# A change to a kernel

A Trainium2 kernel in raw Bass. Each change is traced through the code before it is run; then its result is given, and at the end why.

## The inputs

From the reference program:

~~~python
D_MODEL = 1024
BATCH = 1
SEQ = 256
DEPTH = 2
N_MIXERS = 2
MLA_HEADS = 8
MLA_Q_RANK = 384
MLA_KV_RANK = 256
MLA_NOPE_DIM = 128
MLA_ROPE_DIM = 64
MLA_V_DIM = 128
ROPE_THETA = 10000.0
MOBA_HEADS = 8
MOBA_HEAD_DIM = D_MODEL // MOBA_HEADS
MOBA_BLOCK = 256
MOBA_TOP_K = 3
REL_BUCKETS = 32
REL_MAX_DISTANCE = 1024
D_FF = 4 * D_MODEL
Q_BLOCK = 128
RMS_EPS = 1e-6
N_MLA_LAYERS = (DEPTH + 1) // 2
N_MOBA_LAYERS = DEPTH // 2
DEPTH_2 = 1
GRID_W = 64
CTX_LEN = 256
EPS = 1e-6
NA_HEADS = 8
HEAD_DIM = 64
NA_WIDTH = NA_HEADS * HEAD_DIM
NA_ROWS = 8
NA_COLS = 16
SSD_HEADS = 8
SSD_HEAD_DIM = 64
SSD_WIDTH = SSD_HEADS * SSD_HEAD_DIM
SSD_GROUPS = 2
SSD_STATE = 128
SSD_CONV = 3
SSD_CHUNK = 128
GN = SSD_GROUPS * SSD_STATE
XBC_WIDTH = SSD_WIDTH + 2 * GN
MIX_WIDTH = NA_WIDTH + SSD_WIDTH
IN_WIDTH = 3 * NA_WIDTH + SSD_WIDTH + XBC_WIDTH + 2 * SSD_HEADS
D_FF_2 = 2816
FFN_CONV = 3
_drawn_inputs = setup_inputs
def setup_inputs(seed=0):
    out = dict(first_inputs(seed))
    for name, value in second_inputs(seed + 1).items():
        if name != "x":
            out[name + "_2"] = value
    return out
def setup_inputs(seed=0):
    import zlib
    import numpy as np
    out = dict(_drawn_inputs(seed))
    spreads = {}
    factors = {'mla_q_a_norm': 5.154,
     'mla_kv_a_norm': 3.461,
     'mla_q_nope_norm': 5.835,
     'mla_q_rope_norm': 8.0,
     'mla_k_nope_norm': 7.248,
     'mla_k_rope_norm': 8.0,
     'moba_q_norm': 8.0,
     'moba_k_norm': 8.0,
     'ctx_2': 5.284,
     'ada_b_2': 4.563,
     'norm1_w_2': 3.671,
     'rpb_2': 8.0,
     'ssd_conv_b_2': 57.518,
     'a_log_2': 3.469,
     'ssd_d_2': 64.0,
     'ssd_norm_w_2': 5.502,
     'norm2_w_2': 3.37,
     'ffn_conv_b_2': 35.345}
    for name, (base, spread) in spreads.items():
        noise = np.random.default_rng([zlib.crc32(name.encode()), seed]).standard_normal(out[name].shape)
        drawn = base * np.exp(spread * noise) if base else spread * noise
        out[name] = __import__('jax').numpy.asarray(drawn.astype(out[name].dtype))
    for name, factor in factors.items():
        out[name] = (out[name] * factor).astype(out[name].dtype)
    return out
~~~

## The kernel

This version passes the check below. Parts that the changes do not touch are left out, as marked.

~~~python
import math
from contextlib import ExitStack
import numpy as np
import concourse.bass as bass
from concourse import mybir
F32 = mybir.dt.float32
F32R = mybir.dt.float32r
I32 = mybir.dt.int32
ALU = mybir.AluOpType
ACT = mybir.ActivationFunctionType
AX = mybir.AxisListType
P = 128
T = 256
D = 1024
# ... lines 15 to 20 left out
NA = 512
# ... lines 22 to 36 left out
        out[name] = at
        at += n
    out[None] = at
    return out
# ... lines 41 to 48 stand in the diff
        seq += [(0, s + 1)] if s + 1 < steps else []
        seq.append((1, s))
    return seq
SMALL = [("t5a", 6), ("h0", 4), ("t5b", 18), ("cT", 3), ("kpe", 1), ("qn", 4), ("qp", 2), ("kn", 4), ("att0", 24), ("m0", 4), ("d0", 4),
         ("h1", 4), ("q1", 4), ("k1", 4), ("att1", 24), ("m1", 4), ("d1", 4), ("hx", 4), ("dtrow", 1),
         ("cum", 1), ("cumcol", 1), ("later", 1), ("xsrow", 5), ("state", 2), ("cb", 2),
         ("nq", 2), ("nk", 2), ("na", 32), ("seg", 8), ("yoff", 4), ("yT", 2), ("m2", 4), ("d2", 4)]
def plan():
# ... lines 57 to 62 left out
    for name, n, units, group in GEMMS:
# ... lines 64 to 82 left out
        unit += units
        if name == "mlp0":
            first_unit["ada0"] = unit
            unit += 3
# ... lines 87 to 93 stand in the diff
MLPS = {"mlp0": "d0", "mlp1": "d1"}
GC, GU, RELEASED, SU = plan()
ROOTS = [(0, 2), (2, 8), (8, 40), (40, 48), (48, 56), (0, 2), (0, 2), (8, 40), (0, 2), (0, 2), (0, 2), (0, 2), (0, 2), (0, 2)]
HI0 = dict(h0=0, cT=4, m0=7, h1=11, m1=15, hc=19, hx=23, yT=27, m2=29)
LO = dict(h0=4, m0=8, h1=28, m1=32, hc=52, hx=56, m2=60)
# ... lines 99 to 104 stand in the diff
        seq.append(("P", h))
        if h + 3 < H:
            seq.append(("S", h + 3))
        seq.append(("O", h))
# ... lines 109 to 128 left out
def program(nc, weights, x_in, ctx_in, cols_in, rows_in, consts_in, select_in, pos_col_in, t5_pos_in, t5_cols_in, rpb_in, gates_dram,
            final_dram, t5_dram, out):
    with ExitStack() as stack:
# ... lines 132 to 146 left out
        stat = sbuf("stat", [P, 384])
# ... lines 148 to 174 left out
        xn = view(work, 4096, 2, D)
# ... lines 176 to 193 left out
        nv = view(arena, 2048, 2, NA)
        ncv = view(arena, 3072, 2, NA)
# ... lines 196 to 227 left out
        def act_pair(which, k, a, n):
            return tuple(acts[:, which, p, k * T + a:k * T + a + n] for p in range(2))
# ... lines 230 to 236 left out
        gemm_ready, down_used = sem("gemm_ready"), sem("chunk_used")
# ... lines 238 to 240 left out
        act_hi, act_lo = sem("activation_hi_ready"), sem("activation_lo_ready")
# ... lines 242 to 250 left out
        x_normed = [sem(f"x_normed{t}") for t in range(2)]
# ... lines 252 to 267 left out
        def gbank(u):
            return ps[u % 4]
        def sbank(u):
            return ps[4 + u % 4]
        def gemm_out(eng, u, i=None):
            eng.wait_ge(gemm_ready, u + 1 if i is None else 4 * i + (u + 1))
        def gemm_gone(eng, u):
            eng.wait_ge(gemm_free[u % 4], u // 4 + 1)
# ... lines 276 to 294 left out
        def released(eng, c, i=None, per=0):
            kind, value = RELEASED[c]
            semaphore = {"gemm": gemm_ready, "down": down_used, "small": small_ready}[kind]
# ... lines 298 to 303 left out
        CHUNKS = GC["glu"] + KF2
        def quarters_of(n):
            return att[:, 2048 + 512 * n:2560 + 512 * n].rearrange("p (a b) -> p a b", a=4)
        def place(name, n):
            return (4 * (n // 2), n % 2) if name in RAW else (4 * (n % 2), n // 2)
        def tokens_of(which, part_, k, t):
            return acts[:, which, part_, :].rearrange("p (k n) -> p k n", n=T)[:, k:k + 4, t * P:(t + 1) * P]
        block = stack.enter_context(nc.Block())
        @block.sync
        def _(sp):
# ... lines 314 to 340 left out
            for j in range(3):
                load("mlp1", j)
            sp.wait_ge(gemm_ready, GU["mlp1"])
            sp.dma_start(ctx, ctx_in).then_inc(ctx_in_sb, 16)
# ... lines 345 to 351 stand in the diff
            small_out(sp, SU["nk"] + 1)
            sp.dma_start(select, select_in).then_inc(select_in_sb, 16)
            load("out", 2)
            load("out", 3)
            load("glu", 0)
            load("glu", 1)
            sp.wait_ge(gemm_ready, GU["out"])
# ... lines 359 to 367 left out
            load("glu", 2)
            load_down(1)
            load("glu", 3)
            with sp.Fori(0, 4) as i:
                for step in range(2, 6):
                    load_down(step, i)
                    load("glu", step + 2, i, 4)
            load_down(18)
            load("glu", 20)
            load_down(19)
            load("glu", 21)
            load_down(20)
            load_down(21)
            for t in range(2):
                sp.wait_ge(out_ready, t + 1)
                sp.dma_start(out[:, t, :], xn[:, t, :]).then_inc(stored, 16)
            sp.wait_ge(stored, 32)
        @block.gpsimd
        def _(pool):
# ... lines 387 to 397 left out
            pool.wait_ge(act_lo, LO["m0"])
# ... lines 399 to 425 left out
        def _(pe):
# ... lines 427 to 429 left out
            def gemm_start(u, i=None):
                if u >= 4:
                    pe.wait_ge(gemm_free[u % 4], u // 4 if i is None else i + u // 4)
            def weights_in(c, i=None, pitch=0):
                pe.wait_ge(lo_ready, c + 1 if i is None else pitch * i + (c + 1))
            def slot(c, kts, width):
                return tuple(split[:, c % 2, p, 0:kts * width].rearrange("p (k n) -> p k n", k=kts) for p in range(2))
            def product(out_, a, b, first, last):
                pe.matmul(out_, a[0], b[0], start=first, stop=False)
                pe.matmul(out_, a[0], b[1], start=False, stop=False)
                return pe.matmul(out_, a[1], b[0], start=False, stop=last)
            def flip(u, pieces, large=False):
                (gemm_start if large else small_start)(u)
                for at, src in pieces:
                    k, m = src.shape[0], src.shape[1]
                    ins = pe.transpose((gbank if large else sbank)(u)[0:m, at:at + k], src, ident[0:k, 0:k])
                ins.then_inc(gemm_ready if large else small_ready, 1)
            def rows_to_cols(name, norm=0):
                for t in range(2):
                    if norm:
                        pe.wait_ge(x_normed[t], norm)
# ... lines 451 to 459 left out
            def rows_units(c, u, kts, width, piece, lhs, group=1, i=None, pitch=0, between=None):
                pieces = range(0, width, piece)
                for g in range(group):
                    weights_in(c + g, i, pitch)
                    w = slot(c + g, kts, width)
                    for m, a in enumerate(pieces):
                        for t in range(len(lhs)):
# ... lines 467 to 473 left out
                            if g == group - 1:
                                ins.then_inc(gemm_ready, 1)
                    if g < group - 1:
                        ins.then_inc(down_used, 1)
# ... lines 478 to 486 left out
            def rows_gemm(name, chunks, kts, width, piece, lhs, group=1):
                per = len(lhs) * (width // piece)
                for j in range(0, chunks, group):
                    rows_units(GC[name] + j, GU[name] + per * (j // group), kts, width, piece, lhs, group)
            def rows_of(which, kts=0):
                return [lambda k, t=t: act_pair(which, kts + k, t * P, P) for t in range(2)]
            def cols_unit(c, u, feats, which, i=None, pitch=0, start_=True):
# ... lines 494 to 499 left out
                ins.then_inc(gemm_ready, 1)
            def first_up(c, u, name):
                w = slot(c, KD, 256)
                gemm_start(u)
                for k0 in (0, 4):
                    pe.wait_ge(act_lo, LO[name] - 2 + k0 // 2)
# ... lines 506 to 509 left out
                ins.then_inc(gemm_ready, 1)
            def mlp(name, norm, steps, tiles, turns, after=None, then=None):
# ... lines 512 to 519 left out
                def down(n, s, i=None):
                    weights_in(c0 + n, i, 8)
                    pe.wait_ge(act_lo, LO0[name] + s + 1 if i is None else 4 * i + (LO0[name] + s + 1))
# ... lines 523 to 536 left out
                    if i is not None or s < steps - 1:
                        ins.then_inc(down_used, 1)
# ... lines 539 to 580 left out
            pe.wait_ge(act_lo, LO["h0"])
# ... lines 582 to 591 left out
            rows_gemm("mla_uq", 4, 3, 384, 384, rows_of(1))
            rows_gemm("mla_ukv", 2, 2, 1024, 512, rows_of(1, 3))
# ... lines 594 to 599 left out
            for n in range(2):
                flip(SU["qp"] + n, [(T * a + P * t, xn[:, t, (2 * n + a) * P:(2 * n + a + 1) * P])
# ... lines 602 to 621 left out
            def modulation(layer, n):
                u = GU[f"ada{layer}"]
                if n == 29:
# ... lines 625 to 627 left out
                    gemm_start(u)
                    m = 0
                    for chunk in ((6, 7, 8, 9) if layer else (0, 1, 2, 3, 12, 13, 14, 15)):
                        for f in range(4):
                            ins = pe.matmul(gbank(u)[:, m:m + 1], part[:, chunk, f * P:(f + 1) * P],
                                            const("ones", 0, 1), start=True, stop=True)
                            m += 1
                    ins.then_inc(gemm_ready, 1)
                    for g, chunk in enumerate((10, 11) if layer else (4, 5)):
                        gemm_start(u + 1 + g)
                        pe.matmul(gbank(u + 1 + g)[:, :], const("ones"), part[:, chunk, :], start=True, stop=True)\
                            .then_inc(gemm_ready, 1)
            mlp("mlp0", "m0", 16, 2, 3, lambda n: modulation(0, n), "h1")
            pe.wait_ge(act_lo, LO["h1"] - 2)
            with pe.Fori(0, 3) as i:
                for j in range(2):
                    rows_units(GC["qkv"] + 2 * j, GU["qkv"] + 2 * j, 4, 512, 512, rows_of(0), 2, i, 4,
                               between=lambda: pe.wait_ge(act_lo, LO["h1"]))
# ... lines 646 to 660 left out
            def modulation_and_context(n):
                modulation(1, n)
                if n == 30:
                    pe.wait_ge(normed, 4)
                    for t in range(2):
                        for half in range(2):
# ... lines 667 to 674 stand in the diff
            gemm_start(u)
            w = slot(c, KD, 16)
            for n in range(2):
                for k in range(KD):
                    ins = product(gbank(u)[0:16, T * n:T * n + T], tuple(p[:, k, :] for p in w),
                                  act_pair(n, k, 0, T), k == 0, k == KD - 1)
            ins.then_inc(gemm_ready, 1)
            for j in range(2):
                weights_in(GC["xs"] + j)
                for f in range(2):
                    cols_unit(GC["xs"] + j, GU["xs"] + 2 * j + f, (f, f), (0, 1))
                if j == 0:
                    gemm_gone(pe, GU["dt"])
# ... lines 688 to 692 left out
            weights_in(GC["bc"])
            for f in range(2):
                cols_unit(GC["bc"], GU["bc"] + f, (f, f), (0, 1))
            weights_in(GC["bc"] + 1)
            for f in range(2):
                cols_unit(GC["bc"] + 1, GU["bc"] + 2 + f, (f,), (0,))
            rows_gemm("q", 2, 4, 512, 512, both[:2], 2)
            for j in range(2):
                c, u = GC["k"] + j, GU["k"] + 3 * j
# ... lines 702 to 708 stand in the diff
            small_start(u)
            b = sbank(u)
            pe.matmul(b[0:16, 0:T], dA(0), const("upto"), start=True, stop=False)
            pe.matmul(b[0:16, P:T], dA(1), const("upto", 0, P), start=False, stop=True)
# ... lines 713 to 762 left out
            for u in (GU["k"] + 2, GU["k"] + 5):
                gemm_gone(pe, u)
            for u in range(GU["v"], GU["v"] + 4):
                gemm_gone(pe, u)
            for kind, i in seq_w:
# ... lines 768 to 778 left out
                else:
# ... lines 780 to 783 left out
                    if i % 2 == 0:
                        gemm_start(u)
                    pt = view(att, 2048 + 1024 * (i % 2), 4, T)
                    for k in range(4):
                        val = (nv if k < 2 else ncv)[:, k % 2, i * 64:(i + 1) * 64]
                        ins = pe.matmul(gbank(u)[a:a + 64, 0:T], val, pt[:, k, :], start=k == 0, stop=k == 3)
                    if i % 2:
                        ins.then_inc(gemm_ready, 1)
# ... lines 792 to 804 left out
            for u in (yu, yu + 1):
                gemm_start(u)
            for h in range(H):
                pe.wait_ge(w_mat, h + 1)
                wm = Wm[:, h % 2, :]
                for t, parts in enumerate(([(0, 0), (384, 0), (512, 1)], [(128, 0), (256, 1), (640, 1)])):
# ... lines 811 to 813 left out
                    if h == H - 1:
                        ins.then_inc(gemm_ready, 1)
# ... lines 816 to 839 left out
            pe.wait_ge(act_lo, LO["m2"])
# ... lines 841 to 844 left out
            def down(s, i=None):
                pe.wait_ge(act_lo, LO0["glu"] + s + 1 if i is None else 4 * i + (LO0["glu"] + s + 1))
# ... lines 847 to 868 left out
        def _(act):
# ... lines 870 to 875 left out
            def copy(out_, in_, scale=None):
                if scale is None:
                    return act.activation(out_, in_, ACT.Copy)
                return act.activation(out_, in_, ACT.Copy, scale=scale)
            def split_hi(c, i=None, pitch=0):
# ... lines 881 to 883 left out
                copy(split[:, c % 2, 0, 0:n], raw[:, c % 2, 0:n]).then_inc(hi_ready, 1)
            def used(c, i=None, pitch=0):
                per = {"gemm": 4, "down": pitch // 2}.get(RELEASED[c][0], 0)
                released(act, c, i, per)
                if c + 2 < CHUNKS:
                    split_hi(c + 2, i, pitch)
            def empty(u, dst, n=512, scale=None, a=0):
                gemm_out(act, u)
                src = gbank(u)[:, a:a + n]
                copy(dst, src, scale).then_inc(gemm_free[u % 4], 1)
            def small_empty(u, dst, n=512, scale=None):
                small_out(act, u)
                copy(dst, sbank(u)[:, 0:n], scale).then_inc(small_free[u % 4], 1)
# ... lines 897 to 900 left out
            def pair_empty(u, dst, scale=None):
                small_out(act, u)
                copy(dst, halves(u), scale).then_inc(small_free[u % 4], 1)
            def cols_hi(name, which=0, ns=range(4)):
                for n in ns:
                    k, t = place(name, n)
                    if which:
                        gemm_gone(act, GU[name] + n)
                    else:
                        small_gone(act, SU[name] + n)
                    copy(tokens_of(which, 0, k, t), quarters_of(n)).then_inc(act_hi, 1)
            def x_squares(units, ns, small=False, gated=None):
                for n in ns:
                    if gated is None:
                        (small_gone if small else gemm_gone)(act, units + n)
                    else:
                        act.wait_ge(x_added, gated + n + 1)
                    t, a = n % 2, 512 * (n // 2)
                    act.activation(xn[:, t, a:a + 512], x[:, t, a:a + 512], ACT.Square,
                                   accum_out=stat[:, 72 + n:73 + n]).then_inc(x_sq, 1)
            def norm_second_tile(root):
                act.wait_ge(roots_ready, root)
                copy(xn[:, 1, :], x[:, 1, :], stat[:, 1:2]).then_inc(x_normed[1], 1)
# ... lines 924 to 986 left out
            for n, fs in enumerate((2, 2, 1)):
# ... lines 988 to 992 left out
                ins.then_inc(act_hi, 1)
# ... lines 994 to 996 left out
            for name, dst, each, per in (("mla_uq", q0, 192, 2), ("mla_ukv", kv, 256, 4)):
                for m in range(8):
# ... lines 999 to 1008 left out
                    copy(dst[:, t, 2 * each * p:2 * each * (p + 1)], gbank(u)[:, 0:2 * each])\
# ... lines 1010 to 1020 left out
            def causal_attention(name, count):
# ... lines 1022 to 1033 left out
                def head_out(h):
                    u = SU[name] + unit_c[("O", h)]
                    small_out(act, u)
                    copy(acts[:, 1, 0, h * T:(h + 1) * T], sbank(u)[:, 0:T]).then_inc(out_hi, 1)
# ... lines 1038 to 1049 left out
            def all_used(name, n):
                for j in range(n):
                    used(GC[name] + j)
            def square_relu(name, beside=None, peel=0):
                def hidden(s, i=None):
                    u = GU[name] + s
                    act.activation(relu_t[:, s % 2, :], gbank(u)[:, :], ACT.Relu).then_inc(gemm_free[u % 4], 1)
# ... lines 1057 to 1063 left out
                    copy(hi, square_t[:, s % 2, :]).then_inc(hidden_hi, 1)
                mlp(name, 16, 3, hidden, beside, peel)
            project_and_cols("mla_o", "m0")
            def ctx_products(n, i=None):
# ... lines 1068 to 1073 left out
                for kk in range(4):
                    k = 4 * (j % 2) + kk
                    ins = copy(ctx_term(j, kk), att[:, 2048 * (j % 2) + 512 * kk:2048 * (j % 2) + 512 * (kk + 1)],
# ... lines 1077 to 1080 left out
            cols_hi("h1", 0, range(2))
            used(GC["mlp0"] + 31)
            cols_hi("h1", 0, range(2, 4))
            x_squares(SU["d0"], range(4), True)
            act.wait_ge(roots_ready, 7)
            c0, u0 = GC["qkv"], GU["qkv"]
            with act.Fori(0, 2) as i:
                for j in range(4):
                    used(c0 + j, i, 4)
                    for m in range(j - 1, j + 1) if j % 2 else ():
# ... lines 1091 to 1093 left out
                        act.activation(att[:, 512 * (m % 2):512 * (m % 2) + 512], gbank(u)[:, :], ACT.Square,
                                       scale=stat[:, m % 2:m % 2 + 1]).then_inc(sq_ready, 1)
                        copy(qkv[:, m % 2, bass.ds(i * 1024 + 512 * (m // 2), 512)], gbank(u)[:, :],
                             stat[:, m % 2:m % 2 + 1])\
                            .then_inc(gemm_free[u % 4], 1)
            for j in range(4):
                used(c0 + 8 + j)
                for m in range(j - 1, j + 1) if j % 2 else ():
                    empty(u0 + 8 + m, qkv[:, m % 2, 2048 + 512 * (m // 2):2560 + 512 * (m // 2)],
                          scale=stat[:, m % 2:m % 2 + 1])
            for n in range(4):
                pair_empty(SU["q1"] + n, pair(q1T, n), col("moba_q"))
            for n in range(4):
                pair_empty(SU["k1"] + n, pair(k1T, n), col("moba_k"))
# ... lines 1108 to 1118 stand in the diff
            def softplus():
                act.wait_ge(sp_abs, 1)
                act.activation(tmp(2), tmp(1), ACT.Exp, scale=-1.0).then_inc(sp_exp, 1)
# ... lines 1122 to 1125 left out
            for j in range(4):
                if j == 1:
                    softplus()
                used(GC["xs"] + j)
                for n in (2 * j, 2 * j + 1):
                    u, y, m = conv_units[n]
                    gemm_out(act, u)
                    act.activation(y, gbank(u)[:, 0:m], ACT.Identity, scale=col("conv_w", 3 * n + 1, 1),
                                   bias=col("conv_b", n, 1)).then_inc(conv_mid, 1)
                for n in (2 * j, 2 * j + 1):
                    u, y, m = conv_units[n]
                    gemm_gone(act, u)
                    act.activation(y, y, ACT.Silu).then_inc(conv_act, 1)
            all_used("q", 2)
            for j in range(2):
# ... lines 1141 to 1143 left out
                copy(nkT[:, 2 * j:2 * j + 2, T:2 * T], gbank(u)[:, :].rearrange("p (a b) -> p a b", a=2))\
                    .then_inc(gemm_free[u % 4], 1)
            all_used("z", 2)
            for t in range(2):
# ... lines 1148 to 1156 stand in the diff
            small_out(act, u)
            act.activation(tmp(7), sbank(u)[:, 0:64], ACT.Exp).then_inc(small_free[u % 4], 1)
            for n in range(5):
                dst = (xsr[:, 0], xsr[:, 1], cxsr[:, 0], cxsr[:, 1], Bcr[:, :, :, :].rearrange("p a b c -> p (a b c)"))[n]
# ... lines 1161 to 1167 left out
            def pair_out(p):
                gemm_out(act, GU["na_o"] + p)
                copy(acts[:, 1, 0, p * T:(p + 1) * T], gbank(GU["na_o"] + p)[:, 0:T]).then_inc(out_hi, 1)
            for i in range(2 * H + 1):
# ... lines 1172 to 1177 left out
                if i:
# ... lines 1179 to 1181 left out
                    copy(view(att, 2048 + 1024 * (h % 2), 4, T)[:, :, t * P:(t + 1) * P], halves(u, 4, P))\
# ... lines 1183 to 1189 left out
            for n in range(2):
                u = SU["yT"] + n
                small_out(act, u)
                for a in range(2):
                    k = 4 + 2 * n + a
                    ins = copy(acts[:, 1, 0, k * T:(k + 1) * T], sbank(u)[:, T * a:T * (a + 1)],
                               col("ssd_norm", 2 * n + a, 1))
                ins.then_inc(act_hi, 1)
            project_to_x("out", 0)
            norm_second_tile(13)
            cols_hi("m2")
            used(GC["out"] + 3)
            def glu(s, i=None):
                u, b, k = GU["glu"] + s, s % 2, 0 if i is None else i
                w = cols[:, bass.ds(12 * k + (CA["fconv_w"] + 3 * s + 1), 1)]
                bb = cols[:, bass.ds(4 * k + (CA["fconv_b"] + s), 1)]
                released(act, GC["glu"] + s, i, 4)
                act.activation(gact[:, b, :], gbank(u)[:, 0:T], ACT.Identity, scale=w, bias=bb).then_inc(glu_mid, 1)
                if s + 2 < KF2:
                    split_hi(GC["glu"] + s + 2, i, 4)
# ... lines 1210 to 1212 left out
                copy(acts[:, 1, 0, 512 * b:512 * b + T], prod_t[:, b, :]).then_inc(hidden_hi, 1)
# ... lines 1214 to 1216 left out
                copy(split_down[:, 0, :], raw_down[:, b, :]).then_inc(down_hi, 1)
            glu(0)
            with act.Fori(0, 4) as i:
                for s in range(1, 5):
                    glu(s, i)
            for s in range(17, KF2):
                glu(s)
            x_squares(SU["d2"], range(4), gated=4)
        @block.vector
        def _(v):
# ... lines 1227 to 1251 left out
                    v.tensor_scalar(dst[:, t, :], src[:, t, :], stat[:, t:t + 1], None, ALU.mult).then_inc(normed, 1)
            def means_of_x(norm):
                v.wait_ge(x_sq, 4 * norm)
# ... lines 1255 to 1262 stand in the diff
                step(v.tensor_tensor(stat[:, 4:6], stat[:, 0:2], stat[:, 0:2], ALU.mult))
                settle()
            def norm_x(norm):
                sum_squares_of_x(norm)
                v.tensor_scalar(xn[:, 0, :], x[:, 0, :], stat[:, 0:1], None, ALU.mult).then_inc(x_normed[0], 1)
            def split_lo(c, i=None, pitch=0):
                v.wait_ge(hi_ready, c + 1 if i is None else pitch * i + (c + 1))
                n = chunk_width(c)
                v.tensor_tensor(split[:, c % 2, 1, 0:n], raw[:, c % 2, 0:n], split[:, c % 2, 0, 0:n].bitcast(F32),
                                ALU.subtract).then_inc(lo_ready, 1)
            def used(c, i=None, pitch=0):
                if c + 2 < CHUNKS:
                    split_lo(c + 2, i, pitch)
            def all_used(name, n):
                for j in range(n):
                    used(GC[name] + j)
            def cols_scale(name, n, gain, shift=None, large=False):
                u, (k, _) = (GU if large else SU)[name] + n, place(name, n)
                free = (gemm_free if large else small_free)[u % 4]
                dst = quarters_of(n)
                (gemm_out if large else small_out)(v, u)
                src = (gbank if large else sbank)(u)[:, :].rearrange("p (a b) -> p a b", a=4)
# ... lines 1285 to 1291 left out
            def cols_lo(name, n, which=0):
                k, t = place(name, n)
                v.wait_ge(act_hi, HI0[name] + n + 1)
                v.tensor_tensor(tokens_of(which, 1, k, t), quarters_of(n), tokens_of(which, 0, k, t).bitcast(F32),
                                ALU.subtract).then_inc(act_lo, 1)
                if n == 3:
                    v.wait_ge(act_lo, LO[name])
            def cols_out(name, gain, shift=None):
                for n in range(5):
                    if n < 4:
                        cols_scale(name, n, gain, shift)
                    if n:
                        cols_lo(name, n - 1)
            def scaled_lo(name, n, k0, tiles, gain, hi):
                u = SU[name] + n
                v.wait_ge(act_hi, hi)
                for a in range(tiles):
                    at = (k0 + a) * T
                    ins = v.scalar_tensor_tensor(acts[:, 1, 1, at:at + T], sbank(u)[:, a * T:(a + 1) * T],
                                                 gain[:, a:a + 1], acts[:, 1, 0, at:at + T].bitcast(F32),
                                                 ALU.mult, ALU.subtract)
# ... lines 1313 to 1321 left out
            def add_units(units, ns, small=False, gate=None):
                free, bank = (small_free, sbank) if small else (gemm_free, gbank)
                for n in ns:
# ... lines 1325 to 1333 left out
                for n in ns:
                    (small_gone if small else gemm_gone)(v, units + n)
                if gate is not None:
                    for n in ns:
# ... lines 1338 to 1340 left out
                    v.wait_ge(x_added, 4 * gate + max(ns) + 1)
# ... lines 1342 to 1347 left out
            def project_and_cols(name, to, gain):
# ... lines 1349 to 1355 left out
                for n in range(2):
                    cols_lo(to, n)
# ... lines 1358 to 1360 left out
                for n in range(2, 4):
                    cols_lo(to, n)
# ... lines 1363 to 1573 left out
            def square_relu(name):
                def hidden(s, i=None):
# ... lines 1576 to 1581 left out
                    v.tensor_tensor(acts[:, 1, 1, 512 * b:512 * b + 512], square_t[:, b, :],
                                    acts[:, 1, 0, 512 * b:512 * b + 512].bitcast(F32), ALU.subtract)\
                        .then_inc(act_lo, 1)
# ... lines 1585 to 1610 left out
            def gate_out(u, g):
                gemm_out(v, u)
                dst = gates[:, g // 2, 512 * (g % 2):512 * (g % 2) + 512]
                v.tensor_tensor(dst, gbank(u)[:, :], dst, ALU.add).then_inc(gemm_free[u % 4], 1)
            def modulation(layer, n):
# ... lines 1616 to 1619 left out
                if layer == 0:
                    step(v.tensor_tensor(adac[:, 0:16], gbank(u)[:, 0:16], col("ada_cols", 0, 16), ALU.add))
                    v.tensor_tensor(adac[:, 32:48], gbank(u)[:, 16:32], col("ada_cols", 0, 16), ALU.add)\
                        .then_inc(gemm_free[u % 4], 1)
                else:
                    v.tensor_tensor(adac[:, 16:32], gbank(u)[:, 0:16], col("ada_cols", 16, 16), ALU.add)\
                        .then_inc(gemm_free[u % 4], 1)
                settle()
                gemm_gone(v, u)
# ... lines 1629 to 1643 left out
            cols_lo("h1", 0)
            add_scaled(SU["d0"] + 3, 3)
            cols_lo("h1", 1)
            for n in range(2, 4):
                cols_scale("h1", n, gain)
            for n in range(2, 4):
                cols_lo("h1", n)
# ... lines 1651 to 1663 left out
            for u in range(8):
                gemm_gone(v, GU["qkv"] + u)
# ... lines 1666 to 1674 left out
            v.wait_ge(t5_bias_in, 64)
            causal_attention("att1", 1.0 / math.sqrt(P), lambda h: bias[:, 384 * h:384 * h + 384], H)
            project_and_cols("moba_o", "m1", col("mlp_norm", 8, 8))
            means_of_x(3)
# ... lines 1679 to 1702 stand in the diff
            u = GU["dt"]
            gemm_out(v, u)
            v.tensor_copy(cum, gbank(u)[0:16, :]).then_inc(gemm_free[u % 4], 1)
            conv_units = [(GU["xs"] + f, xsT[:, f, :], 2) for f in range(4)] \
                + [(GU["bc"] + g, BT[:, g, :], 2) for g in range(2)] + [(GU["bc"] + 2 + g, CT[:, g, :], 1) for g in range(2)]
            def outer_taps(n):
                u, y, m = conv_units[n]
                if n % 2 == 0:
                    used(GC["xs"] + n // 2)
                v.wait_ge(conv_mid, n + 1)
                y = y.rearrange("p (a b) -> p a b", a=m)
                src = gbank(u)[:, 0:m * T].rearrange("p (a b) -> p a b", a=m)
# ... lines 1715 to 1737 left out
            for op, b in ((ALU.subtract, lz), (ALU.mult, mk), (ALU.add, lz)):
# ... lines 1739 to 1750 left out
            for n, (u, t, at, heads_) in enumerate(rotated):
                if n == 0:
                    all_used("q", 2)
# ... lines 1754 to 1756 left out
                src = gbank(u)[:, 0:64 * heads_].rearrange("p (h d) -> p h d", d=64)
# ... lines 1758 to 1766 left out
                gemm_gone(v, u)
                dst = nqk[:, t, at:at + 64 * heads_].rearrange("p (h d) -> p h d", d=64)
                step(v.tensor_tensor(dst[:, :, 0:32], tm[0], tm[1], ALU.subtract))
                ins = v.tensor_tensor(dst[:, :, 32:64], tm[2], tm[3], ALU.add)
                if n == len(rotated) - 1:
                    ins.then_inc(nqk_ready, 1)
                else:
# ... lines 1774 to 1780 stand in the diff
            u = SU["cumcol"]
            small_out(v, u)
            v.tensor_copy(stat[:, 256:320], sbank(u)[:, 0:64]).then_inc(small_free[u % 4], 1)
# ... lines 1784 to 1826 left out
            def pair_lo(p):
                u = GU["na_o"] + p
                v.wait_ge(out_hi, 2 * H + p + 1)
                v.tensor_tensor(acts[:, 1, 1, p * T:(p + 1) * T], gbank(u)[:, 0:T],
                                acts[:, 1, 0, p * T:(p + 1) * T].bitcast(F32), ALU.subtract)\
# ... lines 1832 to 1841 left out
            def decay(h):
# ... lines 1843 to 1846 left out
                for n, (a, e, src, t) in enumerate(parts):
                    c = 256 + 16 * t + h if n < 2 else 256 + 32 + 16 * t + 8 + h
                    ins = v.tensor_scalar(E[:, h % 2, a:e], sbank(u)[:, src:src + e - a], stat[:, c:c + 1], 0.0,
                                          ALU.subtract, ALU.min)
# ... lines 1851 to 1882 left out
            for t in range(2):
                u = GU["y"] + t
                gemm_out(v, u)
                v.tensor_tensor(yrow[:, t, :], gbank(u)[:, :], yrow[:, t, :], ALU.add).then_inc(gemm_free[u % 4], 1)
# ... lines 1887 to 1909 left out
            for n in range(2):
                scaled_lo("yT", n, 4 + 2 * n, 2, col("ssd_norm", 2 * n, 2), HI0["yT"] + n + 1)
            project_to_x("out", 0)
            norm_x(5)
            cols_out("m2", adac[:, 56:64], adac[:, 16:24])
            used(GC["out"] + 3)
            def glu(s, i=None):
                u, b, k = GU["glu"] + s, s % 2, 0 if i is None else i
                v.wait_ge(glu_mid, 4 * k + (s + 1))
                for tap in (0, 2):
                    w = cols[:, bass.ds(12 * k + (CA["fconv_w"] + 3 * s + tap), 1)]
                    y = gact[:, b, 1:T] if tap == 0 else gact[:, b, 0:T - 1]
                    src = gbank(u)[:, 0:T - 1] if tap == 0 else gbank(u)[:, 1:T]
# ... lines 1923 to 1929 left out
                if s + 2 < KF2:
                    split_lo(GC["glu"] + s + 2, i, 4)
                v.wait_ge(glu_act, 4 * k + (s + 1))
                v.tensor_tensor(prod_t[:, b, :], gbank(u)[:, T:2 * T], gact[:, b, :], ALU.mult)\
                    .then_inc(gemm_free[u % 4], 1)
                v.wait_ge(hidden_hi, 4 * k + (HID0["glu"] + s + 1))
                v.tensor_tensor(acts[:, 1, 1, 512 * b:512 * b + T], prod_t[:, b, :],
                                acts[:, 1, 0, 512 * b:512 * b + T].bitcast(F32), ALU.subtract).then_inc(act_lo, 1)
                v.wait_ge(down_hi, 4 * k + (s + 1))
                v.tensor_tensor(split_down[:, 1, :], raw_down[:, b, :], split_down[:, 0, :].bitcast(F32), ALU.subtract)\
                    .then_inc(down_lo, 1)
            glu(0)
            with v.Fori(0, 4) as i:
                st.enter(i, 4)
                for s in range(1, 5):
                    glu(s, i)
            st.leave(4)
            for s in range(17, KF2):
                glu(s)
            add_units(SU["d2"], range(4), small=True, gate=1)
            sum_squares_of_x(6)
            v.wait_ge(final_in, 16)
            for t in range(2):
                v.scalar_tensor_tensor(xn[:, t, :], x[:, t, :], stat[:, t:t + 1], final, ALU.mult, ALU.mult)\
# ... lines 1954 to 1985 left out
def kernel(**inputs):
# ... lines 1987 to 1989 left out
    def chunks(w, kts, width):
        k, n = w.shape
        w = w.reshape(k // (P * kts), kts, P, n // width, width)
        return np.ascontiguousarray(w.transpose(3, 0, 2, 1, 4).reshape(-1, P, kts * width))
    w2 = g["w_in_2"][0]
    up, nf = g["ffn_w_up_2"][0], FF2 // P
    glu_up = np.concatenate([chunks(up[:, :FF2], KD, P).reshape(nf, P, KD, P),
                             chunks(up[:, FF2:], KD, P).reshape(nf, P, KD, P)], 3).reshape(nf, P, SLOT)
    def mlp(layer):
        parts = (chunks(g["mlp_w_in"][layer], KD, 256), chunks(g["mlp_w_out"][layer], 2, D))
        return np.stack([parts[down][step] for down, step in alternate(FF // 256)])
    ada = g["ada_w_2"][0].reshape(2, 4, P, 12, 512).transpose(3, 0, 2, 1, 4).reshape(24, P, 2048)
    weights = {
        "mla_in": chunks(g["mla_w_in"][0], 4, 352), "mla_uq": chunks(g["mla_w_uq"][0], 3, 384),
        "mla_ukv": chunks(g["mla_w_ukv"][0], 2, 1024), "mla_o": chunks(g["mla_w_o"][0], 4, 512),
        "mlp0": mlp(0), "qkv": chunks(g["moba_w_qkv"][0], 4, 512), "moba_o": chunks(g["moba_w_o"][0], 4, 512),
# ... lines 2006 to 2012 stand in the diff
        return a.reshape(-1, P).T
    ada_b = g["ada_b_2"][0].reshape(6, D)
    col = {
        "attn_norm": tiles(g["attn_norm"]), "mlp_norm": tiles(g["mlp_norm"]),
# ... lines 2017 to 2039 left out
    rpb_l = np.empty((2, 64, 2, H, 4, 64), np.float32)
# ... lines 2041 to 2045 left out
    t5_pos = np.empty((4, BUCKETS, 448), np.int32)
# ... lines 2047 to 2058 left out
    rows_tiled = lambda a: np.ascontiguousarray(a.reshape(2, P, D).transpose(1, 0, 2))
    data = {
        "x": rows_tiled(g["x"][0]), "ctx": rows_tiled(g["ctx_2"][0]),
        "cols": np.ascontiguousarray(np.concatenate([col[k] for k in COLS], 1)),
        "rows": np.concatenate([row[k].reshape(-1) for k in ROWS])[None],
        "consts": consts, "select": select,
        "pos_col": np.ascontiguousarray(g["positions"].reshape(2, P).T), "t5_pos": t5_pos.reshape(P, 448),
        "t5_cols": t5_cols.reshape(P, 66),
        "rpb": np.ascontiguousarray(rpb_l.reshape(P, 4096)),
        "gates": np.ascontiguousarray(ada_b[[2, 5]].reshape(1, 2 * D)), "final": g["final_norm_w_2"].reshape(1, D),
# ... lines 2069 to 2083 left out
    return np.ascontiguousarray(got.reshape(P, 2, D).transpose(1, 0, 2).reshape(1, T, D))
~~~

## The check

Each version is built for the chip and then run in the instruction-level simulator with its race detector on. The run must end, and the outputs must be finite and agree with the reference within bounds. A version can fail by a data race, a semaphore race, a deadlock, NaN or inf, wrong values, a read of memory that it has not written, or a refusal by the build. The simulator fills memory that was never written with NaN and refuses most reads of bytes that still belong to an earlier tile. The race detector takes semaphore waits and drains, with what follows from them, as order. Queue order serves between TensorE's matmuls and transposes, except in the row-tile case below; on another engine it does not order a compute instruction's write after an earlier compute instruction's read, whatever the distance. It also counts as data races, when nothing orders them, two engines on one PSUM bank and 32-partition quadrant, reads included; two matmuls from different row tiles of one tiling mode into one bank and quadrant; and two Pool instructions in which different Q7 cores both read or both write the same 16 partitions, the cores being counted from each operand's start partition. A wait on an engine's compute instruction covers its earlier compute instructions. Most reads of SBUF or PSUM bytes last written under another tensor's name are refused, padding included.

## Change 1, to the kernel above

~~~diff
--- before.py
+++ after.py
@@ -41,8 +41,8 @@
 CA, RA, KA = starts(COLS), starts(ROWS), starts(CONSTS)
 GEMMS = [("mla_in", 4, 4, 2), ("mla_uq", 4, 8, 1), ("mla_ukv", 2, 8, 1), ("mla_o", 4, 4, 2), ("mlp0", 32, 16, 1),
          ("qkv", 12, 12, 2), ("moba_o", 4, 4, 2), ("mlp1", 32, 16, 1),
-         ("dt", 1, 1, 1), ("xs", 2, 4, 1), ("bc", 2, 4, 1), ("q", 2, 2, 2), ("k", 2, 6, 1), ("z", 2, 2, 2),
-         ("v", 2, 4, 2), ("out", 4, 4, 2), ("glu", 22, 22, 1)]
+         ("v", 2, 4, 2), ("dt", 1, 1, 1), ("xs", 2, 4, 1), ("bc", 2, 4, 1), ("q", 2, 2, 2), ("k", 2, 6, 1), ("z", 2, 2, 2),
+         ("out", 4, 4, 2), ("glu", 22, 22, 1)]
 def alternate(steps):
     seq = [(0, 0), (0, 1), (1, 0)]
     for s in range(1, steps):
@@ -87,7 +87,7 @@
         if name == "mlp1":
             first_unit["ada1"], first_unit["hc"] = unit, unit + 3
             unit += 7
-        if name == "v":
+        if name == "z":
             first_unit["na_o"], first_unit["y"] = unit, unit + 4
             unit += 6
     return first_chunk, first_unit, released, small
@@ -99,6 +99,7 @@
 LO0 = dict(mlp0=8, mlp1=32, glu=60)
 HID0 = dict(mlp0=0, mlp1=16, glu=32)
 RAW = ("m0", "h1", "m1")
+HC_ORDER = (1, 3, 0, 2)
 def causal_order():
     seq = [("S", 0), ("S", 1), ("S", 2)]
     for h in range(H):
@@ -345,7 +346,7 @@
             load_mlp("mlp1", 3, 3)
             sp.wait_ge(ada_used, 24)
             sp.dma_start(bias[:, :], rpb_in).then_inc(rpb_loaded, 16)
-            for name in ("dt", "xs", "bc", "q", "k", "z", "v"):
+            for name in ("v", "dt", "xs", "bc", "q", "k", "z"):
                 load_all(name)
             load("out", 0)
             load("out", 1)
@@ -667,8 +668,29 @@
                             flip(GU["hc"] + 2 * t + half,
                                  [(P * f, ctx[:, t, (4 * half + f) * P:(4 * half + f + 1) * P]) for f in range(4)], True)
             mlp("mlp1", "m1", 16, 2, 3, modulation_and_context)
+            def values(c, which):
+                for t in range(2):
+                    n = GU["v"] + t + (0 if which else 2)
+                    if c == 0:
+                        gemm_start(n)
+                    for k in range(4):
+                        ins = product(gbank(n)[:, :], act_pair(which, 4 * (1 - c) + k, t * P, P),
+                                      tuple(p[:, k, :] for p in slot(GC["v"] + c, 4, 512)),
+                                      c == 0 and k == 0, c == 1 and k == 3)
+                    if c:
+                        ins.then_inc(gemm_ready, 1)
+                if c == 0 and not which:
+                    ins.then_inc(down_used, 1)
+            weights_in(GC["v"])
+            pe.wait_ge(act_lo, LO["hc"] - 2)
+            values(0, 1)
             rows_to_cols("hx", 1)
+            weights_in(GC["v"] + 1)
+            pe.wait_ge(act_lo, LO["hc"])
+            values(1, 1)
             pe.wait_ge(act_lo, LO["hx"])
+            values(0, 0)
+            values(1, 0)
             both = rows_of(0) + rows_of(1)
             c, u = GC["dt"], GU["dt"]
             weights_in(c)
@@ -702,7 +724,6 @@
                 rows_units(c, u, KD, 256, 256, both[:2])
                 cols_unit(c, u + 2, (0, 1), (1, 1))
             rows_gemm("z", 2, 4, 512, 512, both[:2], 2)
-            rows_gemm("v", 2, 4, 512, 512, both, 2)
             pe.wait_ge(dA_ready, 1)
             dA = lambda t: stat[:, 160 + 16 * t:176 + 16 * t]
             u = SU["cum"]
@@ -1108,11 +1129,22 @@
             causal_attention("att1", H)
             project_and_cols("moba_o", "m1")
             square_relu("mlp1")
-            x_squares(SU["d1"], range(4), True)
-            cols_hi("hc", 1)
+            def context_hi(ns):
+                for n in ns:
+                    gemm_gone(act, GU["hc"] + n)
+                    copy(tokens_of(1, 0, 4 * (n % 2), n // 2), quarters_of(n)).then_inc(act_hi, 1)
+            context_hi(HC_ORDER[:2])
+            x_squares(SU["d1"], range(3), True)
+            used(GC["mlp1"] + 31)
+            x_squares(SU["d1"], (3,), True)
+            context_hi(HC_ORDER[2:])
             norm_second_tile(11)
+            for t in range(2):
+                empty(GU["v"] + t, ncv[:, t, :])
             cols_hi("hx")
-            used(GC["mlp1"] + 31)
+            all_used("v", 2)
+            for t in range(2):
+                empty(GU["v"] + 2 + t, nv[:, t, :])
             conv_units = [(GU["xs"] + f, xsT[:, f, :], 512) for f in range(4)] \
                 + [(GU["bc"] + g, BT[:, g, :], 512) for g in range(2)] \
                 + [(GU["bc"] + 2 + g, CT[:, g, :], 256) for g in range(2)]
@@ -1148,9 +1180,6 @@
                 u = GU["z"] + t
                 gemm_out(act, u)
                 act.activation(sz[:, t, :], gbank(u)[:, :], ACT.Silu).then_inc(gemm_free[u % 4], 1)
-            all_used("v", 2)
-            for m in range(4):
-                empty(GU["v"] + m, (nv if m < 2 else ncv)[:, m % 2, :])
             small_gone(act, SU["cumcol"])
             act.activation(stat[:, 320:384], stat[:, 256:320], ACT.Exp).then_inc(ecum_ready, 1)
             u = SU["later"]
@@ -1255,8 +1284,10 @@
                 step(v.tensor_tensor(stat[:, 0:2], stat[:, 72:74], stat[:, 74:76], ALU.add))
                 settle()
                 means_of(0, [(2, D)])
-            def sum_squares_of_x(norm):
+            def sum_squares_of_x(norm, beside=None):
                 means_of_x(norm)
+                if beside:
+                    beside()
                 v.wait_ge(roots_ready, len(roots))
             def squared_root(root):
                 v.wait_ge(roots_ready, root)
@@ -1679,24 +1710,32 @@
             squared_root(9)
             v.wait_ge(ctx_in_sb, 16)
             norm_rows(ctx, ctx, xn)
+            def context_lo(ms):
+                for m in ms:
+                    n = HC_ORDER[m]
+                    v.wait_ge(act_hi, HI0["hc"] + m + 1)
+                    v.tensor_tensor(tokens_of(1, 1, 4 * (n % 2), n // 2), quarters_of(n),
+                                    tokens_of(1, 0, 4 * (n % 2), n // 2).bitcast(F32), ALU.subtract).then_inc(act_lo, 1)
             def modulation_and_context(n):
                 modulation(1, n)
                 if n == 30:
                     for m in range(4):
                         cols_scale("hc", m, adac[:, 64:72], adac[:, 32:40], True)
+                    context_lo((0, 1))
             mlp("mlp1", 16, 3, 12, square_relu("mlp1"), lambda n, i=None: ada_half(1, n, i), after=modulation_and_context)
             for n in range(4):
                 add_scaled(SU["d1"] + n, n)
             for n in range(4):
                 small_gone(v, SU["d1"] + n)
-            norm_x(4)
-            for n in range(4):
-                cols_lo("hc", n, 1)
+            sum_squares_of_x(4, lambda: used(GC["mlp1"] + 31))
+            v.tensor_scalar(xn[:, 0, :], x[:, 0, :], stat[:, 0:1], None, ALU.mult).then_inc(x_normed[0], 1)
+            context_lo((2, 3))
             for layer in range(2):
                 for g in range(2):
                     gemm_gone(v, GU[f"ada{layer}"] + 1 + g)
+            v.wait_ge(act_lo, LO["hc"])
             cols_out("hx", adac[:, 48:56], adac[:, 0:8])
-            used(GC["mlp1"] + 31)
+            all_used("v", 2)
             z_, az, ez, uz, lz, se, mk = (tmp(k) for k in range(7))
             dt = stat[:, 96:160]
             used(GC["dt"])
@@ -1774,7 +1813,6 @@
                     step(ins)
             settle()
             all_used("z", 2)
-            all_used("v", 2)
             u = SU["cum"]
             small_out(v, u)
             v.tensor_copy(cum, sbank(u)[0:16, :]).then_inc(small_free[u % 4], 1)
@@ -2006,7 +2044,7 @@
         "mlp1": mlp(1), "ada": np.ascontiguousarray(ada), "dt": chunks(w2[:, 3072:], 8, 16),
         "xs": chunks(w2[:, 2048:2560], 8, 256), "bc": chunks(w2[:, 2560:3072], 8, 256),
         "q": chunks(w2[:, 0:512], 4, 512), "k": chunks(w2[:, 512:1024], 8, 256),
-        "v": chunks(w2[:, 1024:1536], 4, 512), "z": chunks(w2[:, 1536:2048], 4, 512),
+        "v": np.ascontiguousarray(chunks(w2[:, 1024:1536], 4, 512)[::-1]), "z": chunks(w2[:, 1536:2048], 4, 512),
         "out": chunks(g["w_out_2"][0], 4, 512), "glu": glu_up, "glu_down": chunks(g["ffn_w_down_2"][0], 1, D),
     }
     def tiles(a):
~~~

### Trace

1. Hunks in order.
- `GEMMS`: `v` moves ahead of `dt`, renumbering chunks and units.
- `plan`: the `na_o` and `y` units are now reserved after `z`.
- `HC_ORDER = (1, 3, 0, 2)` is new.
- SP: `v` is loaded first.
- PE: `values` is added around `rows_to_cols("hx", 1)`. It uses gemm banks, `acts` and `down_used`. The old `rows_gemm("v", ...)` goes.
- ACT: `context_hi`, `used(mlp1+31)` and the `ncv`/`nv` empties move; the old empties go.
- Vector: `beside`, `context_lo`, the norm of x written out, an `act_lo` wait, and `all_used("v", 2)` moved.
- Host: the chunks of `v` are reversed.

2. Units. mla_in to mla_o take 24, mlp0 16 gives 40, ada0 gives 43, qkv 55, moba_o 59, mlp1 75. So ada1=75, hc=78..81, v=82..85, dt=86, xs=87..90, bc=91..94, q=95,96, k=97..102, z=103,104, na_o=105..108, y=109,110. Before, dt was 82, z ended at 100 and v was 101..104. dt to z shift by four, so each keeps its bank; na_o stays at 105. The numbering is whole.

3. Do the banks free in time for `values`? `gemm_start(82)` waits `gemm_free[2] >= 20`. Units 2, 6, ..., 78 are twenty, the last being the vector `cols_scale("hc", 0)`. Unit 83 needs 79, 84 needs 80, 85 needs 81; all four scales run at n == 30. dt (86) needs 82, freed by the ACT `empty(GU["v"] + t, ncv[...])`.

4. Are the accumulation groups sound? `values(0, 1)` opens units 82 and 83 in banks 2 and 3 with start on k == 0; `values(1, 1)` closes them. Between them come the `hx` transposes, `(gbank if large else sbank)` with large False, in banks 4 to 7. A first matmul clears only its own bank's bits by the Trainium skill's page "PSUM — Partial Sum Buffer", so the partial sums stand. `values(0, 0)` opens banks 0 and 1 only.

5. Completion counts. `gemm_ready` rises for 82, 83 in `values(1, 1)`, then 84, 85 in `values(1, 0)`. Chunk 0 is last read in `values(0, 0)`, where `if c == 0 and not which` gives one `down_used`. That is what a group of two gave in `rows_units` (`if g < group - 1`). It now falls between the mlp1 increments and those of q, as in `GEMMS`. Chunk 1 is last read by unit 85, the fourth unit.

6. Weights against features. `chunks(..., 4, 512)` gives chunk 0 the k tiles 0..3 and chunk 1 tiles 4..7; `[::-1]` swaps them. PE reads `4 * (1 - c) + k`: c=0 gives 4..7, c=1 gives 0..3. Shape stays [2, 128, 2048]. For which=1, n = GU+t goes to `ncv`; for which=0, GU+2+t goes to `nv`. Old rows m<2 were `rows_of(0)`, thus `nv`. The same values result.

7. hc order. A flip writes unit 2t+half with tiles 4*half onward. `HC_ORDER` 1 and 3 give half 1 with t 0 and 1: tiles 4..7. Then 0 and 2 give tiles 0..3. `context_hi` and `context_lo` both use `4 * (n % 2), n // 2`. `act_hi` goes 20..23 in that order, and `context_lo` waits `HI0["hc"] + m + 1` by position m, not n. `act_lo` stands at 48 after the sixteen mlp1 hiddens; two give 50 = `LO["hc"] - 2`, four give 52. PE waits match what each `values` reads.

8. Does the early context write strike the mlp1 hidden? Hidden parts sit at `acts[:, 1, 1, 512 * b:512 * b + 512]`, with `square_t[:, b, :]` matching ACT's `square_t[:, s % 2, :]`, so columns 0..1023. Tiles 4..7 are columns 1024..2047: disjoint from down(14) and down(15). Tiles 0..3 do overlap. ACT writes them after `x_squares(..., (3,), True)`, whose `small_gone` on the last d1 unit follows the last down matmuls. Vector's low parts wait for ACT's highs.

9. Could vector `context_lo((0, 1))` at n == 30 hang? It waits for `act_hi` 20, which ACT gives after `square_relu("mlp1")`. `alternate(16)` puts up(15) at index 29, down(14) at 30, down(15) at 31. If vector handled hidden 15 after this callback, `act_lo` would miscount. The vector `mlp` lines are left out, so this order is not visible; the index of up(15), below 30, favours hidden 15 first. ACT's `used` of chunk 30 needs PE's down(14), not a later vector step.

10. The hand-off after mlp1. ACT: `context_hi(1, 3)`, squares 0..2, `used(31)`, square 3, `context_hi(0, 2)`. `used(31)` needs the small release of the last down and the raw v1 load; SP loads `v` first, into the slot freed by chunk 31's low split. Vector: `means_of_x` waits for all squares, then `beside` splits v1 low after `hi_ready`, then the root wait. Neither engine needs the other's later step. PE's `weights_in(GC["v"] + 1)` is met there.

11. Next loop: ACT waits for units 82 and 83 before `cols_hi("hx")`. PE needs x_normed 0 and 1 (both issued earlier), v1 low, and `act_lo` 52 from `context_lo((2, 3))`. None needs hx highs. The four flips go to four small banks freed by d1. Then vector `cols_out` waits on ACT highs, which follow the empties. PE then sees 56 and runs `values(0, 0)`, `values(1, 0)`; ACT's `all_used` splits dt and xs0, and vector's `all_used("v", 2)` does likewise before `used(GC["dt"])`. No cycle.

12. `quarters_of(n)` is overwritten by hx scales. Vector has waited `act_hi` 23 in `context_lo`, covering ACT's reads, and `v.wait_ge(act_lo, LO["hc"])` covers its own reads, replacing the wait that `cols_lo` made at n == 3.

13. The removed empties came after z. PE's `gemm_gone` on v no longer implies ACT's z work. `nkT` is covered by the explicit k+2 and k+5 waits, `nqk` by its own semaphore; `sz` is written before `ecum_ready` on ACT, and a later ACT semaphore covers it.

14. `ncv` and `nv` at arena 3072 and 2048 are written earlier. Is something there still live? Attention readers ended before mlp1, and ACT waits for PE unit 82. `tmp(7)` is written after the old empties, so the tmp set plausibly lies apart. The other arena views and the rotation temporaries are left out.

15. Weighing: counts, banks, weight order and waits agree. The riskiest new access is the early hc write into `acts[:, 1]` while down(15) runs, closed by the column split of step 8 and the `small_gone` waits. What remains open is unseen: arena overlap (wrong values or a race) and the vector `mlp` order (a hang). The forecast is a pass.

Verdict before the run: it passes the check (chance of passing: 77 in 100).

### Result

The version passed the check.

## Why change 1 passed

A near version deadlocked:

~~~text
DeadlockException: Deadlock detected!
simulate(): machine quiescent with 14 timeline(s) still parked — deadlock:
  Core 0: DVE waits for ACT, ACT waits for PE, PE waits for DVE.
  The program has branches, so an instruction said to be still to come may never run.
  Core 0: DVE is stuck at I-7092 (TensorTensor, kernel.py:1284): x_squares_summed (Sem145) is 12 and must be >= 16. ACT I-5777 (Activation, kernel.py:940) would add 1, but comes 64 instructions after I-5655, where ACT is stuck; 11 more instructions would add to it.
  Core 0: ACT is stuck at I-
~~~

From that version to this one:

~~~diff
--- before.py
+++ after.py
@@ -1717,6 +1717,4 @@
                     v.tensor_tensor(tokens_of(1, 1, 4 * (n % 2), n // 2), quarters_of(n),
                                     tokens_of(1, 0, 4 * (n % 2), n // 2).bitcast(F32), ALU.subtract).then_inc(act_lo, 1)
-            sum_squares_of_x(4, lambda: used(GC["mlp1"] + 31))
-            v.tensor_scalar(xn[:, 0, :], x[:, 0, :], stat[:, 0:1], None, ALU.mult).then_inc(x_normed[0], 1)
             def modulation_and_context(n):
                 modulation(1, n)
@@ -1730,4 +1728,6 @@
             for n in range(4):
                 small_gone(v, SU["d1"] + n)
+            sum_squares_of_x(4, lambda: used(GC["mlp1"] + 31))
+            v.tensor_scalar(xn[:, 0, :], x[:, 0, :], stat[:, 0:1], None, ALU.mult).then_inc(x_normed[0], 1)
             context_lo((2, 3))
             for layer in range(2):
~~~

The place most easily broken is the vector engine's new `sum_squares_of_x(4, lambda: used(GC["mlp1"] + 31))`. It begins with `v.wait_ge(x_sq, 4 * norm)`, a wait for 16. Norms 1 to 3 account for 12. The next four increments come from ACT's `x_squares(SU["d1"], ...)`, which wait by `small_gone` until the `d1` banks are emptied. That work belongs to the vector engine itself: `mlp("mlp1", ...)`, then `add_scaled(SU["d1"] + n, n)`. The code decides the case: a wait must stand after the same engine's instructions that its producer depends on. Here it stands after the `add_scaled` and `small_gone` loops.

The near version placed it before `def modulation_and_context(n)`, ahead of the whole vector side of mlp1. Its message fits: `x_squares_summed` is 12 and must be >= 16, and DVE waits for ACT, ACT for PE, PE for DVE. ACT's adding instruction I-5777 comes 64 after I-5655, where it is stuck, likely inside mlp1. PE likely lacks the low weight and hidden parts that the blocked vector engine still has to give; the message does not name those waits.

In the passing order ACT's `used(GC["mlp1"] + 31)` before square 3 is also safe. It needs PE's release and the loaded chunk, and no vector work after the `x_sq` wait.

On a chip. No chip run of this version is shown, and a pass in the simulator leaves that open.

The trace in hindsight. The forecast was right. Step 10 decided it: ACT's three squares, `used(31)`, the fourth square, and the vector wait for all squares before `beside`. It says "Neither engine needs the other's later step" but does not name the `add_scaled` calls that must come before the wait; the near version failed because its wait came ahead of them. Recounts agree: v at units 82 to 85, `act_lo` 48, 50, 52, 56, up(15) at index 29. Steps 9, 13 and 14 rested partly on left-out lines (vector `mlp`, later semaphores, arena views), and step 10 on the unseen `RELEASED` entry for the last chunk. The pass settles their doubts in the simulator: no hang from the callback at n == 30, and no race or wrong value from the early `nv` and `ncv` writes.

To carry over. When a norm or a weight split is moved around an MLP, check that each new wait stands after those instructions of the same engine that the awaited producer needs, here `add_scaled` before the wait for the squares.
